# A change to a kernel

A Trainium2 kernel in Tile. Each change is traced through the code before it is run; then its result is given, and at the end why.

## The inputs

From the reference program:

~~~python
D_MODEL = 1024
BATCH = 1
SEQ = 512
DEPTH = 2
GRID_W = 64
CTX_LEN = 256
MIX_WIDTH = D_MODEL
RET_WIDTH = MIX_WIDTH // 2
POOL_WIDTH = MIX_WIDTH - RET_WIDTH
RET_HEADS = 4
RET_HEAD_DIM = RET_WIDTH // RET_HEADS
RET_CHUNK = 128
POOL_WINDOWS = (2, 4, 8, 16)
POOL_GROUPS = len(POOL_WINDOWS)
POOL_GROUP_DIM = POOL_WIDTH // POOL_GROUPS
IN_PROJ_WIDTH = 4 * RET_WIDTH + POOL_WIDTH
IN_PROJ_SPLITS = (RET_WIDTH, 2 * RET_WIDTH, 3 * RET_WIDTH, 4 * RET_WIDTH)
N_GROUPS = 4
EXPERTS_PER_GROUP = 8
N_EXPERTS = N_GROUPS * EXPERTS_PER_GROUP
TOP_K = 2
EXPERT_FF = D_MODEL // 2
MOE_BLOCK = 128
ROPE_BASE = 10000.0
NORM_EPS = 1e-6
kernel_name = "hybrid_retention_pool_hmoe_dit"
_drawn_inputs = setup_inputs
def setup_inputs(seed: int = 0) -> dict:
    key = jax.random.key(seed)
    ks = jax.random.split(key, 24)
    f32 = jnp.float32
    def nrm(k, shape, scale):
        return jax.random.normal(k, shape, f32) * scale
    gamma0 = 1.0 - 2.0 ** (-5.0 - np.arange(RET_HEADS, dtype=np.float32))
    logit0 = jnp.asarray(np.log(gamma0 / (1.0 - gamma0)), f32)
    return {
        "x": nrm(ks[0], (BATCH, SEQ, D_MODEL), 1.0),
        "c": nrm(ks[1], (BATCH, D_MODEL), 1.0),
        "ctx": nrm(ks[2], (BATCH, CTX_LEN, D_MODEL), 1.0),
        "c_ctx": nrm(ks[3], (D_MODEL,), 1.0),
        "ada_w": nrm(ks[4], (DEPTH, D_MODEL, 6 * D_MODEL), 0.5 * D_MODEL ** -0.5),
        "ada_b": nrm(ks[5], (DEPTH, 6 * D_MODEL), 0.02),
        "norm1_g": 1.0 + nrm(ks[6], (DEPTH, D_MODEL), 0.1),
        "w_in": nrm(ks[7], (DEPTH, D_MODEL, IN_PROJ_WIDTH), D_MODEL ** -0.5),
        "decay_fwd": logit0[None, :] + nrm(ks[8], (DEPTH, RET_HEADS), 0.05),
        "decay_bwd": logit0[None, :] + nrm(ks[9], (DEPTH, RET_HEADS), 0.05),
        "pool_w": nrm(ks[10], (DEPTH, POOL_GROUPS, POOL_GROUP_DIM, POOL_GROUP_DIM), POOL_GROUP_DIM ** -0.5),
        "pool_scale": 1.0 + nrm(ks[11], (DEPTH, POOL_WIDTH), 0.1),
        "w_out": nrm(ks[12], (DEPTH, MIX_WIDTH, D_MODEL), MIX_WIDTH ** -0.5),
        "norm2_g": 1.0 + nrm(ks[13], (DEPTH, D_MODEL), 0.1),
        "router_g_w": nrm(ks[14], (DEPTH, D_MODEL, N_GROUPS), D_MODEL ** -0.5),
        "router_g_b": nrm(ks[15], (DEPTH, N_GROUPS), 0.01),
        "router_e_w": nrm(ks[16], (DEPTH, D_MODEL, N_EXPERTS), D_MODEL ** -0.5),
        "router_e_b": nrm(ks[17], (DEPTH, N_EXPERTS), 0.01),
        "exp_w_gate": nrm(ks[18], (DEPTH, N_EXPERTS, D_MODEL, EXPERT_FF), D_MODEL ** -0.5),
        "exp_w_up": nrm(ks[19], (DEPTH, N_EXPERTS, D_MODEL, EXPERT_FF), D_MODEL ** -0.5),
        "exp_w_down": nrm(ks[20], (DEPTH, N_EXPERTS, EXPERT_FF, D_MODEL), EXPERT_FF ** -0.5),
        "final_norm_g": 1.0 + nrm(ks[21], (D_MODEL,), 0.1),
    }
def setup_inputs(seed=0):
    import zlib
    import numpy as np
    out = dict(_drawn_inputs(seed))
    spreads = {}
    factors = {'router_g_b': 32.017, 'router_e_b': 6.64}
    for name, (base, spread) in spreads.items():
        noise = np.random.default_rng([zlib.crc32(name.encode()), seed]).standard_normal(out[name].shape)
        drawn = base * np.exp(spread * noise) if base else spread * noise
        out[name] = __import__('jax').numpy.asarray(drawn.astype(out[name].dtype))
    for name, factor in factors.items():
        out[name] = (out[name] * factor).astype(out[name].dtype)
    return out
~~~

## The kernel

This version passes the check below. Parts that the changes do not touch are left out, as marked.

~~~python
import math
from contextlib import ExitStack
import concourse.bass as bass
import concourse.tile as tile
from concourse import mybir
from concourse._compat import with_exitstack
F32 = mybir.dt.float32
F16 = mybir.dt.float16
BF16 = mybir.dt.bfloat16
I32 = mybir.dt.int32
AF = mybir.ActivationFunctionType
ALU = mybir.AluOpType
AX = mybir.AxisListType
ET = mybir.EngineType
D = 1024
NLAT = 512
NCTX = 256
DEPTH = 2
H = 4
KC = 8
NE = 32
FF = 512
CAP = 96
WS = 64.0
IWS = 1.0 / WS
VS = 1024.0
# ... lines 27 to 39 stand in the diff
    pd = ctx.enter_context(tc.tile_pool(name="d", bufs=1, space=bass.MemoryType.DRAM))
# ... lines 41 to 46 stand in the diff
        return ps_.tile(shape, dt, name=name, tag="S")
    def P(shape, name="pt"):
        return pp.tile(shape, F32, name=name, tag="P")
    V, A, Q, T = nc.vector, nc.scalar, nc.gpsimd, nc.tensor
    modr = [pd.tile([4, 2, D], F32, name=f"modr{l}") for l in range(DEPTH)]
    xs = [pd.tile([6 * 128, D], F32, name=f"xs{l}") for l in range(DEPTH)]
    items = []
    def ada_item(l, s, c):
        return ("ada", l, s, c), a["ada_w"][l, :, s * 2048:(s + 1) * 2048].rearrange(
            "(p c) f -> p c f", c=KC)[:, c, :], [128, 2048]
# ... lines 57 to 59 left out
    def wout_item(l, n, hf):
        return ("wout", l, n, hf), a["w_out"][l, hf * 512:(hf + 1) * 512, n * 512:(n + 1) * 512].rearrange(
            "(c p) f -> p c f", p=128), [128, 4, 512]
    def exp_item(l, e, m, hf):
        if m < 2:
            src = a[("exp_w_gate", "exp_w_up")[m]][l, e, hf * 512:(hf + 1) * 512, :].rearrange(
                "(c p) f -> p c f", p=128)
            return ("exp", l, e, m, hf), src, [128, 4, 512]
# ... lines 68 to 83 stand in the diff
        if l:
            items += [ada_item(*q) for q in ada_pre]
        for n in range(20):
            mi, sub = divmod(n, 4)
            if sub < 2 and mi < 4:
                items.append(win_item(l, MATS[mi + 1], sub))
            if mi == 4 and sub >= 2:
# ... lines 91 to 103 stand in the diff
    def get(*key):
        assert items[st["ng"]][0] == key, (items[st["ng"]][0], key)
        if key not in raws:
            st["depth"] = max(st["depth"], 1)
            pump()
        t = raws.pop(key)
        st["ng"] += 1
        return t
    cf = pc.tile([128, a["cf"].shape[1]], F32, name="cf")
    cv = pc.tile([128, KC, 2], F32, name="cv")
    sel = pc.tile([128, KC, 32], F32, name="sel")
    x_src = a["x"][0]
    c_src = a["ctx"][0]
    def x_tile_src(i):
        return x_src[i * 128:(i + 1) * 128, :] if i < 4 else c_src[(i - 4) * 128:(i - 3) * 128, :]
    nc.sync.dma_start(out=cv, in_=a["cvec"])
    xt = []
    for j in range(3):
        t = G([128, 2, D], F32, "x")
        for i2 in range(2):
# ... lines 124 to 131 stand in the diff
        nonlocal o_
        r = cf[:, o_:o_ + n]
        o_ += n
# ... lines 135 to 145 stand in the diff
    par = pc.tile([128, a["par"].shape[1]], F32, name="par")
    nc.scalar.dma_start(out=par, in_=a["par"])
    rw = par[:, 0:2 * KC * 36].rearrange("p (l c n) -> p l c n", l=2, c=KC)
    rb = par[:, 576:576 + 72].rearrange("p (l n) -> p l n", l=2)
    psc = par[:, 648:656].rearrange("p (l g) -> p l g", l=2)
    dec = par[:, 656:672]
    V.memset(sel, 0.0)
# ... lines 153 to 172 stand in the diff
    V.tensor_scalar(u, dec, -1.0, None, op0=ALU.mult)
    V.tensor_tensor(u, u, dec, op=ALU.max)
    A.activation(u, u, AF.Exp, scale=-1.0)
    V.tensor_scalar(z, u, 2.0, None, op0=ALU.add)
    V.reciprocal(z, z)
    V.tensor_tensor(z, z, u, op=ALU.mult)
    V.tensor_tensor(z2, z, z, op=ALU.mult)
    V.memset(acc, 1.0 / 19.0)
    for n in range(17, 0, -2):
        V.tensor_tensor(acc, acc, z2, op=ALU.mult)
        V.tensor_scalar(acc, acc, 1.0 / n, None, op0=ALU.add)
    V.tensor_tensor(acc, acc, z, op=ALU.mult)
    V.tensor_scalar(lg, dec, 0.0, None, op0=ALU.min)
# ... lines 186 to 195 stand in the diff
    def ada_chunk(l, s, c):
        if c == 0:
            bt = W([128, 512], F32, "adab")
            nc.sync.dma_start(out=bt, in_=a["adab"][l, s])
            gt = W([128, 512], F32, "adag")
            nc.sync.dma_start(out=gt, in_=a["gm"][l, s])
            adaps[l, s] = (P([128, 512], "adap"), bt, gt)
        raw = get("ada", l, s, c)
        pt, bt, gt = adaps[l, s]
# ... lines 205 to 211 left out
        V.tensor_tensor(bt, pt, bt, op=ALU.add)
# ... lines 213 to 215 left out
        else:
            for j in range(4):
                sec = 2 * (s - 1) + j // 2
                nc.sync.dma_start(out=modr[l][sec, :, (j % 2) * 512:(j % 2 + 1) * 512],
                                  in_=bt[32 * j:32 * j + 2, :])
    def ada_columns():
        while ada_late:
            l, bt = ada_late.pop()
            for j in range(4):
                tp = P([128, 4, 32], "abp")
                for m in range(4):
# ... lines 227 to 234 stand in the diff
        sq = W([128, D], BF16, "sqj")
        ss = S([128, 1], F32, "ss")
        A.activation(sq, xin, AF.Square, accum_out=ss)
        V.tensor_scalar(ss, ss, 1.0 / D, EPS, op0=ALU.mult, op1=ALU.add)
        Q.tensor_tensor(ss, ss, mhalf[:, 0:1], op=ALU.pow)
        return ss
    def conv_half(t, hi, lo):
        A.activation(hi, t, AF.Copy, scale=WS)
        V.scalar_tensor_tensor(lo, t, WS, hi, op0=ALU.mult, op1=ALU.subtract)
# ... lines 244 to 247 left out
        hi, lo = convs[kind, l, g]
# ... lines 249 to 252 left out
        T.matmul(o, lhsT=lh, rhs=rh, start=first, stop=False)
        T.matmul(o, lhsT=lh, rhs=rl, start=False, stop=False)
        T.matmul(o, lhsT=ll, rhs=rh, start=False, stop=last)
    def split(hi, lo, src, eng=None):
        A.activation(hi, src, AF.Copy)
        (eng or V).tensor_tensor(lo, src, hi, op=ALU.subtract)
# ... lines 259 to 263 left out
        for v, t0, nt in SEGS:
# ... lines 265 to 276 left out
    def mod_flush(keep=0):
# ... lines 278 to 283 left out
        sc = abT[l][:, 8 + c, v:v + 1]
        sh = abT[l][:, c, v:v + 1]
        hi = hTh[:, c, :] if v == 0 else hTc[:, 0, c, :]
        lo = hTl[:, c, :] if v == 0 else hTc[:, 1, c, :]
# ... lines 288 to 298 left out
        for v, t0, nt in SEGS:
# ... lines 300 to 311 left out
    def proj_T(hT, wt, col, do_ctx=True, do_lat=True):
        hTh, hTl, hTc = hT
        hi, lo = wt
        sl = slice(col * 128, (col + 1) * 128)
        pl = pcx = None
        if do_lat:
            pl = P([128, 512], "pjl")
            for c in range(KC):
                mm3(pl, hi[:, c, sl], lo[:, c, sl], hTh[:, c, :], hTl[:, c, :], c == 0, c == KC - 1)
        if do_ctx:
            pcx = P([128, 512], "pjc")[:, 0:256]
            for c in range(KC):
                mm3(pcx, hi[:, c, sl], lo[:, c, sl], hTc[:, 0, c, :], hTc[:, 1, c, :], c == 0, c == KC - 1)
        return pl, pcx
    def proj_v(hT, wt, vt):
        hTh, hTl, hTc = hT
        hi, lo = wt
        sl = slice(256, 384)
        for t0, nt in ((0, 4), (4, 2)):
            pv = P([128, 4, 128], "pjv")
            for i in range(nt):
                for c in range(KC):
                    if t0 == 0:
                        ah, al = hTh[:, c, i * 128:(i + 1) * 128], hTl[:, c, i * 128:(i + 1) * 128]
                    else:
# ... lines 337 to 421 stand in the diff
            streams.append((544, 256, pcx, 512))
            Q.memset(p0[:, 520:544], 0.0)
            Q.memset(p0[:, 800:808], 0.0)
        else:
# ... lines 426 to 439 stand in the diff
    def pool_back(l, g, pf, mix, pwt):
        w = WINS[g]
        cur, p0, streams = pf
        for o, n, _, t0 in streams:
            hw = w // 2
            V.tensor_tensor(cur[:, o:o + hw], cur[:, o:o + hw], edge[:, g, 0:hw], op=ALU.mult)
# ... lines 446 to 450 left out
        for o, n, _, t0 in streams:
# ... lines 452 to 457 left out
    def mixer(l, hT, ctx_out):
        mix = (G([128, KC, 512], F16, "mixh"), G([128, KC, 512], F16, "mixl"),
# ... lines 460 to 463 left out
        def sub_work():
            n = next(steps)
            mi, sub = divmod(n, 4)
            if sub < 2 and mi < 4:
                conv_w("win", l, MATS[mi + 1], sub)
            if mi == 4 and sub >= 2:
# ... lines 470 to 484 stand in the diff
            pl, pcx = proj_T(hT, wt, g, do_ctx=ctx_out)
            fr = pool_front(l, g, pl, pcx)
            sub_work()
# ... lines 488 to 537 stand in the diff
        rt = Route(l, nt)
        h2 = []
        rows = []
        h2f_t = {}
        hb_t = {}
        pys = {}
        XS = {}
        def y_mm(i, n, chunks, last):
            hi, lo = wts[n]
            if (i, n) not in pys:
                pys[i, n] = [P([128, 512], "py"), 0]
            pyt, k = pys[i, n]
            for c in chunks:
                if i < 4:
                    ah, al = mh[:, c, i * 128:(i + 1) * 128], ml[:, c, i * 128:(i + 1) * 128]
                else:
                    ah, al = (mc[:, q, c, (i - 4) * 128:(i - 3) * 128] for q in range(2))
# ... lines 555 to 583 stand in the diff
            for q in range(2):
# ... lines 585 to 591 stand in the diff
            hb_t[i] = hbs
        def rt_mm(i):
            hbs = hb_t.pop(i)
            pr = P([128, 512], "prl")
            for c in range(KC):
                T.matmul(pr[:, 0:36], lhsT=hbs[c // 4][:, (c % 4) * 128:(c % 4 + 1) * 128], rhs=rw[:, l, c, :],
# ... lines 598 to 646 stand in the diff
    class Route:
        def __init__(self, l, nt):
            self.nt = nt
            self.tmp = G([128, nt, 220], F32, "rtmp")
            self.L = self.tmp[:, :, 0:36]
            self.oh = W([128, nt, 32], F16, "roh")
# ... lines 653 to 725 left out
        def overflow(self):
            nt = self.nt
            cnt = P([128, 512], "cnt")[:, 0:32]
            for j in range(nt):
                T.matmul(cnt, lhsT=ones16, rhs=self.oh[:, j, :], start=(j == 0), stop=(j == nt - 1))
            ov = self.ov
            nb, cu, cv_ = ov[:, 0], ov[:, 1], ov[:, 2]
            V.tensor_copy(cv_, cnt)
            V.tensor_scalar(nb, cv_, float(CAP), None, op0=ALU.is_gt)
            m = 2
            while m * CAP < nt * 128:
                V.scalar_tensor_tensor(nb, cv_, float(m * CAP), nb, op0=ALU.is_gt, op1=ALU.add)
                m += 1
            src, dst = nb, cu
            for k_ in (1, 2, 4, 8, 16):
                V.tensor_copy(dst[:, 0:k_], src[:, 0:k_])
                V.tensor_tensor(dst[:, k_:], src[:, k_:], src[:, 0:32 - k_], op=ALU.add)
                src, dst = dst, (cv_ if dst is cu else cu)
            self.nb, self.cum = nb, src
            V.tensor_copy(self.novi, src[0:1, 31:32])
# ... lines 746 to 749 left out
        xh = W([128, KC, CAP], F16, "xh")
# ... lines 751 to 768 left out
        sv = S([128, 8], F32, "sv")
        si = S([128, 1], I32, "si")
# ... lines 771 to 780 left out
        hi, lo = w
        xh, xl = xe
# ... lines 783 to 788 left out
        A.activation(sg, pg_, AF.Silu, scale=IWS)
        return sg
    def act_up(pu, sg):
        V.scalar_tensor_tensor(sg, pu, IWS, sg, op0=ALU.mult, op1=ALU.mult)
        at = W([128, 2, 4, CAP], F16, "at")
# ... lines 794 to 796 left out
    def down(w, at, sv, yt):
        hi, lo = w
        for n in range(2):
            pt = P([128, 512], "pdn")
# ... lines 801 to 803 left out
            A.activation(yt[0:CAP, n * 512:(n + 1) * 512], pt[0:CAP, :], AF.Copy, scale=sv[0:CAP, 1:2])
    def gate_rows(yg, sv, g2r, nv):
        if nv == 1:
            return [g2r[0:CAP, 0, n * 512:(n + 1) * 512] for n in range(2)]
        gs = []
        for n in range(2):
# ... lines 810 to 817 stand in the diff
    def scatter(l, yg, si, gs, eng):
        yt = yg[:, 0, :]
        for n in range(2):
            yn = yt[0:CAP, n * 512:(n + 1) * 512]
            eng.tensor_tensor(yn, yn, gs[n], op=ALU.mult)
        Q.indirect_dma_start(
# ... lines 824 to 826 left out
    def conv_e(l, e, m, hf):
        if hf == 0:
            shp = [128, KC, 512] if m < 2 else [128, 4, 1024]
            convs[l, e, m] = (G(shp, F16, "whi"), G(shp, F16, "wlo"))
        hi, lo = convs[l, e, m]
        t = get("exp", l, e, m, hf)
        k_ = 4 if m < 2 else 2
        conv_half(t, hi[:, k_ * hf:k_ * hf + k_, :], lo[:, k_ * hf:k_ * hf + k_, :])
        pump()
    def moe(l, h2, rt, nt):
        nv = 2 if nt > 4 else 1
        posm, v4 = rt.posm, rt.v4
        pes = {}
        def prep(e):
            pe = W([128, nt, CAP], F16, "pe")
            make_sel(pe, posm[:, :, e:e + 1], nt)
            pes[e] = pe
        def front_x(e):
            return gather(h2, pes[e], nt)
# ... lines 846 to 891 stand in the diff
        bc = pc.tile([128, 6], F32, name=f"bc{l}")
        eix = pc.tile([1, 1], I32, name=f"eix{l}")
        V.memset(bc[:, 0:1], -1.0)
        with tc.If(nov > 0):
            with tc.For_i(0, nov) as _i:
                V.tensor_scalar(bc[:, 0:1], bc[:, 0:1], 1.0, None, op0=ALU.add)
# ... lines 898 to 912 left out
                pb = W([128, nt, 1], F32, "pb2")
# ... lines 914 to 916 left out
                for q in range(4):
                    V.tensor_tensor(pm, v4[:, :, :, q], eqb, op=ALU.mult)
                    vf = W([128, nt], F32, "vf2")
                    V.tensor_reduce(vf, pm, axis=AX.X, op=ALU.add)
                    V.tensor_copy(vb[:, :, q], vf)
                pe = W([128, nt, CAP], F16, "pe")
                make_sel(pe, pb, nt)
# ... lines 924 to 930 stand in the diff
                    nm = ("exp_w_gate", "exp_w_up", "exp_w_down")[m]
                    rr, k_ = (512, 4) if m < 2 else (256, 2)
                    for hf in range(2):
                        raw = rawb.rearrange("p (c n) -> p c n", c=k_)
                        nc.sync.dma_start(out=raw, in_=a[nm][l, bass.ds(ev, 1), hf * rr:(hf + 1) * rr, :].rearrange(
# ... lines 936 to 944 left out
                yg = G([128, 2, D], F32, "ye")
                gs = gate_rows(yg, sv, g2r, nv)
                down(ws[2], at, sv, yg[:, 0, :])
                scatter(l, yg, si, gs, V)
# ... lines 949 to 961 stand in the diff
        if c % 4 == 3:
            conv_w("win", 0, 4, c // 4)
# ... lines 964 to 973 stand in the diff
        t = G([128, 2, D], F32, "x")
        for i2 in range(2):
            i = 2 * j + i2
            (nc.sync if i2 else nc.scalar).dma_start(out=t[:, i2, :], in_=xs[0][i * 128:(i + 1) * 128, :])
        xt.append(t)
    conv_w("win", 1, 4, 0)
    conv_w("win", 1, 4, 1)
    for q in ada_pre:
        ada_chunk(*q)
# ... lines 983 to 992 stand in the diff
    for i in range(4):
        xx = G([128, D], F32, "xf")
        (nc.sync if i % 2 else nc.scalar).dma_start(out=xx, in_=xs[1][i * 128:(i + 1) * 128, :])
        ss = rms(xx, i)
        V.scalar_tensor_tensor(xx, xx, ss, fg, op0=ALU.mult, op1=ALU.mult)
        (nc.sync if i % 2 else nc.scalar).dma_start(out=out[0, i * 128:(i + 1) * 128, :], in_=xx)
def _constants(np):
    f = np.float32
    p = np.arange(128)
    ident = np.eye(128, dtype=f)
    inv = (f(10000.0) ** (-np.arange(32, dtype=f) / f(32))).astype(f)
    t = np.arange(512)
    rows, cols = (t // 64).astype(f), (t % 64).astype(f)
# ... lines 1006 to 1008 left out
    cos, sin = np.cos(ang).astype(f), np.sin(ang).astype(f)
    sin = sin * np.where(blk % 2 == 0, f(-1), f(1))[:, None]
    edge = np.ones((4, 16), f)
    for g, w in enumerate(WINS):
        h = w // 2
        for i in range(h):
            edge[g, i] = f(w) / f(h + i)
# ... lines 1016 to 1030 stand in the diff
    f = np.float32
    o = {n: g[n] for n in ("x", "ctx", "ada_w", "pool_w", "w_out", "exp_w_gate", "exp_w_up", "exp_w_down")}
    o["cf"] = _constants(np)
    o["cvec"] = np.ascontiguousarray(
        np.stack([g["c"].reshape(128, KC), g["c_ctx"].reshape(128, KC)], axis=2))
    w = g["w_in"].reshape(DEPTH, D, 5, 4, 128)
# ... lines 1037 to 1071 left out
~~~

## The check

Each version is built for the chip and then run in the instruction-level simulator with its race detector on. The run must end, and the outputs must be finite and agree with the reference within bounds. A version can fail by a data race, a semaphore race, a deadlock, NaN or inf, wrong values, a read of memory that it has not written, or a refusal by the build. The simulator fills memory that was never written with NaN and refuses most reads of bytes that still belong to an earlier tile. Tile gives a tile its slot at its first write; tiles of one tag take their slots in the order in which the code first writes them, while other ready work may be reordered; a deadlock over slots is found when the kernel is built.

## Change 1, to the kernel above

~~~diff
--- before.py
+++ after.py
@@ -27,13 +27,15 @@
 EPS = 1e-6
 KSC = 128.0 ** -0.5
 WINS = (2, 4, 8, 16)
-NG_BUFS = 21
-C_LAT = [(0, 512)]
+NG = 14
+NR = 7
+CF0 = 491
 @with_exitstack
 def kernel_body(ctx: ExitStack, tc: tile.TileContext, a: dict, out: bass.AP):
     nc = tc.nc
     pc = ctx.enter_context(tc.tile_pool(name="const", bufs=1))
-    pg = ctx.enter_context(tc.tile_pool(name="g", bufs=NG_BUFS))
+    pg = ctx.enter_context(tc.tile_pool(name="g", bufs=NG))
+    prw = ctx.enter_context(tc.tile_pool(name="r", bufs=NR))
     pw = ctx.enter_context(tc.tile_pool(name="w", bufs=10))
     ps_ = ctx.enter_context(tc.tile_pool(name="s", bufs=4))
     pp = ctx.enter_context(tc.tile_pool(name="p", bufs=8, space=bass.MemoryType.PSUM))
@@ -41,6 +43,8 @@
     ctx.enter_context(tc.manual_schedule())
     def G(shape, dt, name):
         return pg.tile(shape, dt, name=name, tag="G")
+    def R(shape, dt, name):
+        return prw.tile(shape, dt, name=name, tag="R")
     def W(shape, dt, name="wt"):
         return pw.tile(shape, dt, name=name, tag="W")
     def S(shape, dt=F32, name="st"):
@@ -68,16 +72,12 @@
         src = a["exp_w_down"][l, e, hf * 256:(hf + 1) * 256, :].rearrange("(c p) f -> p c f", p=128)
         return ("exp", l, e, m, hf), src, [128, 2, 1024]
     MATS = [4, 0, 1, 2, 3]
-    ada_plan = [[], []]
-    ak = [(0, s, c) for s in (1, 2) for c in range(KC)] + [(1, 0, c) for c in range(KC)]
-    for n in range(20):
-        take = 2 if n < 4 else 1
-        ada_plan[0].append([ak.pop(0) for _ in range(take)])
-    assert not ak
-    ak = [(1, s, c) for s in (1, 2) for c in range(KC)]
-    ada_pre = [ak.pop(0) for _ in range(8)]
-    for n in range(20):
-        ada_plan[1].append([ak.pop(0)] if ak else [])
+    ak = [(0, s, c) for s in (1, 2) for c in range(KC)]
+    ada_plan = [[[ak.pop(0)] if ak else [] for _ in range(20)]]
+    ada_gap = [(1, 0, c) for c in range(KC)]
+    ada_pre = [(1, 1, c) for c in range(KC)]
+    ak = [(1, 2, c) for c in range(KC)]
+    ada_plan.append([[ak.pop(0)] if ak else [] for _ in range(20)])
     items += [ada_item(0, 0, c) for c in range(KC)]
     for l in range(DEPTH):
         items += [win_item(l, 4, 0), win_item(l, 4, 1)]
@@ -91,13 +91,17 @@
                 items.append(wout_item(l, 0, sub - 2))
             items += [ada_item(*q) for q in ada_plan[l][n]]
         items += [wout_item(l, 1, 0), wout_item(l, 1, 1)]
-        items += [exp_item(l, e, m, hf) for e in range(NE) for m in range(3) for hf in range(2)]
+        ex = [exp_item(l, e, m, hf) for e in range(NE) for m in range(3) for hf in range(2)]
+        items += ex[:2]
+        if l == 0:
+            items += [ada_item(*q) for q in ada_gap]
+        items += ex[2:]
     st = {"nl": 0, "ng": 0, "depth": 4}
     raws = {}
     def pump():
         while st["nl"] < len(items) and st["nl"] - st["ng"] < st["depth"]:
             key, src, shape = items[st["nl"]]
-            t = G(shape, F32, "raw")
+            t = R(shape, F32, "raw")
             nc.sync.dma_start(out=t, in_=src)
             raws[key] = t
             st["nl"] += 1
@@ -124,8 +128,8 @@
             (nc.sync if i2 else nc.scalar).dma_start(out=t[:, i2, :], in_=x_tile_src(2 * j + i2))
         xt.append(t)
         if j == 0:
-            nc.scalar.dma_start(out=cf[:, 0:585], in_=a["cf"][:, 0:585])
-    st["depth"] = 8
+            nc.scalar.dma_start(out=cf[:, 0:CF0], in_=a["cf"][:, 0:CF0])
+    st["depth"] = NR
     pump()
     o_ = 0
     def cslice(n):
@@ -135,11 +139,13 @@
         return r
     ident = cslice(128)
     edge = cslice(64).rearrange("p (g e) -> p g e", g=4)
-    iot = cslice(96)
+    iot = cslice(128)
     iot32 = cslice(32)
     tokv = cslice(6)
     oneadd = cslice(3)
-    dtab_f = cslice(256)
+    pcol = cslice(2)
+    dtab = cslice(128)
+    assert o_ == CF0
     cosT = cslice(512)
     sinT = cslice(512)
     assert o_ == a["cf"].shape[1]
@@ -153,20 +159,16 @@
     A.activation(sel[:, :, 0:2], cv, AF.Silu)
     ones_c = pc.tile([128, 1], F32, name="ones_c")
     V.memset(ones_c, 1.0 / 128.0)
-    mhalf = pc.tile([128, 4], F32, name="mhalf")
+    mhalf = pc.tile([128, 8], F32, name="mhalf")
     V.memset(mhalf, -0.5)
     ones16 = pc.tile([128, 128], F16, name="ones16")
     V.memset(ones16, 1.0)
     tri16 = pc.tile([128, 128], F16, name="tri16")
     dpos = pc.tile([128, 128], F32, name="dpos")
     dneg = pc.tile([128, 128], F32, name="dneg")
-    V.tensor_scalar(tri16, dtab_f[:, 128:256], 0.0, None, op0=ALU.is_gt)
-    V.tensor_scalar(dpos, dtab_f[:, 128:256], 0.0, None, op0=ALU.max)
-    V.tensor_scalar(dneg, dtab_f[:, 128:256], -1.0, 0.0, op0=ALU.mult, op1=ALU.max)
-    dt16 = pc.tile([128, 7, 128], F16, name="dt16")
-    for r in range(7):
-        V.tensor_scalar(dt16[:, r, :], dtab_f[:, 128:256], float((r - 3) * 128), None, op0=ALU.add)
-    dflat = dt16.rearrange("p r n -> p (r n)")
+    V.tensor_scalar(tri16, dtab, 0.0, None, op0=ALU.is_gt)
+    V.tensor_scalar(dpos, dtab, 0.0, None, op0=ALU.max)
+    V.tensor_scalar(dneg, dtab, -1.0, 0.0, op0=ALU.mult, op1=ALU.max)
     lg = pc.tile([128, 16], F32, name="lg")
     lgx = pc.tile([128, 4, 16], F32, name="lgx")
     u, z, z2, acc = (lgx[:, i, :] for i in range(4))
@@ -186,10 +188,14 @@
     V.scalar_tensor_tensor(lg, acc, -2.0, lg, op0=ALU.mult, op1=ALU.add)
     nlg = pc.tile([128, 16], F32, name="nlg")
     V.tensor_scalar(nlg, lg, -1.0, None, op0=ALU.mult)
-    lg256 = pc.tile([128, 16], F32, name="lg256")
-    V.tensor_scalar(lg256, lg, 256.0, None, op0=ALU.mult)
-    lg512 = pc.tile([128, 16], F32, name="lg512")
-    V.tensor_scalar(lg512, lg, 512.0, None, op0=ALU.mult)
+    lg128 = pc.tile([128, 16], F32, name="lg128")
+    V.tensor_scalar(lg128, lg, 128.0, None, op0=ALU.mult)
+    cdec = pc.tile([128, 16], F32, name="cdec")
+    A.activation(cdec, lg128, AF.Exp)
+    kdec = pc.tile([128, 16], F32, name="kdec")
+    for j in range(4):
+        V.tensor_scalar(kdec[:, 4 * j:4 * j + 4], lg[:, 4 * j:4 * j + 4], pcol[:, j % 2:j % 2 + 1], None, op0=ALU.mult)
+    A.activation(kdec, kdec, AF.Exp)
     abT = [pc.tile([128, 16, 2], F32, name=f"abT{l}") for l in range(DEPTH)]
     adaps = {}
     ada_late = []
@@ -227,8 +233,8 @@
                     T.transpose(tp[:, m, :], bt[32 * j:32 * j + 32, m * 128:(m + 1) * 128],
                                 ident[32 * j:32 * j + 32, 32 * j:32 * j + 32])
                 V.tensor_copy(abT[l][:, 4 * j:4 * j + 4, :], tp[:, :, 0:2])
-    def mod_rows(l, sec, nv=2):
-        t = G([128, nv, D], F32, "modrow")
+    def mod_rows(l, sec, nv=2, tmp_=True):
+        t = (R if tmp_ else G)([128, nv, D], F32, "modrow")
         nc.scalar.dma_start(out=t, in_=modr[l][sec, 0:nv].unsqueeze(0).to_broadcast([128, nv, D]))
         return t
     def rms(xin, i):
@@ -337,85 +343,130 @@
                         ah, al = hTc[:, 0, c, i * 128:(i + 1) * 128], hTc[:, 1, c, i * 128:(i + 1) * 128]
                     mm3(pv[:, i, :], ah, al, hi[:, c, sl], lo[:, c, sl], c == 0, c == KC - 1)
             A.activation(vt[:, t0:t0 + nt, :], pv[:, 0:nt, :], AF.Copy, scale=IWS)
-    def rope_out(pl, pcx, dst):
+    def rope_out(pl, pcx, dst, sc):
         if pl is not None:
             sw = W([128, 512], F32, "sw")
             for b in range(4):
-                A.activation(sw[32 * (b ^ 1):32 * (b ^ 1) + 32, :], pl[32 * b:32 * b + 32, :], AF.Copy, scale=IWS)
-            V.scalar_tensor_tensor(dst[:, 0:512], pl, IWS, cosT, op0=ALU.mult, op1=ALU.mult)
+                A.activation(sw[32 * (b ^ 1):32 * (b ^ 1) + 32, :], pl[32 * b:32 * b + 32, :], AF.Copy, scale=sc)
+            V.scalar_tensor_tensor(dst[:, 0:512], pl, sc, cosT, op0=ALU.mult, op1=ALU.mult)
             Q.tensor_tensor(sw, sw, sinT, op=ALU.mult)
             Q.tensor_tensor(dst[:, 0:512], dst[:, 0:512], sw, op=ALU.add)
         if pcx is not None:
-            A.activation(dst[:, 512:768], pcx, AF.Copy, scale=IWS)
-    def strips(l, h):
-        kf = l * 8 + h
-        kb = l * 8 + 4 + h
-        t = G([128, 896 + 640], F32, "strip")
-        F, Gs = t[:, 0:896], t[:, 896:1536]
-        A.activation(F[:, 0:384], dflat[:, 0:384], AF.Exp, scale=nlg[:, kb:kb + 1])
-        A.activation(F[:, 512:896], dflat[:, 512:896], AF.Exp, scale=lg[:, kf:kf + 1])
-        dg = W([128, 128], F32, "dg")
-        V.tensor_scalar(dg, dpos, lg[:, kf:kf + 1], None, op0=ALU.mult)
-        V.scalar_tensor_tensor(dg, dneg, lg[:, kb:kb + 1], dg, op0=ALU.mult, op1=ALU.add)
-        A.activation(F[:, 384:512], dg, AF.Exp)
-        V.tensor_tensor(F[:, 384:512], F[:, 384:512], ident, op=ALU.add)
-        A.activation(Gs, dflat[:, 256:896], AF.Exp, scale=lg[:, kf:kf + 1], bias=lg256[:, kf:kf + 1])
-        for m0, n in ((0, 512), (512, 128)):
-            g2 = W([128, 512], F32, "g2")
-            A.activation(g2[:, :n], dflat[:, 256 + m0:256 + m0 + n], AF.Exp, scale=nlg[:, kb:kb + 1],
-                         bias=lg512[:, kb:kb + 1])
-            Q.tensor_tensor(Gs[:, m0:m0 + n], Gs[:, m0:m0 + n], g2[:, :n], op=ALU.add)
-        return F, Gs
+            A.activation(dst[:, 512:768], pcx, AF.Copy, scale=sc)
     def mix_dst(mix, ch, t0, n):
         mh, ml, mc = mix
         if t0 == 0:
             return mh[:, ch, :], ml[:, ch, :]
         return mc[:, 0, ch, :], mc[:, 1, ch, :]
+    def r3(x):
+        return x.rearrange("p (t d) -> p t d", d=128)
+    def ret_tables(l, h):
+        kf, kb = l * 8 + h, l * 8 + 4 + h
+        t = W([128, 3, 128], F32, "dtb")
+        dm, qf, qb = t[:, 0], t[:, 1], t[:, 2]
+        V.tensor_scalar(dm, dpos, lg[:, kf:kf + 1], None, op0=ALU.mult)
+        V.scalar_tensor_tensor(dm, dneg, lg[:, kb:kb + 1], dm, op0=ALU.mult, op1=ALU.add)
+        A.activation(dm, dm, AF.Exp)
+        A.activation(qf, iot, AF.Exp, scale=lg[:, kf:kf + 1], bias=lg[:, kf:kf + 1])
+        A.activation(qb, iot, AF.Exp, scale=nlg[:, kb:kb + 1], bias=lg128[:, kb:kb + 1])
+        V.tensor_tensor(dm, dm, ident, op=ALU.add)
+        return t
+    def ret_k(job):
+        l, h, kt = job["l"], job["h"], job["kt"]
+        kf, kb = l * 8 + h, l * 8 + 4 + h
+        rt1 = job["rt1"] = R([128, 2, 768], F32, "kfb")
+        for t0, nt in ((0, 4), (4, 2)):
+            pk = P([128, 512], "pk")
+            for i in range(nt):
+                T.transpose(pk[:, i * 128:(i + 1) * 128], kt[:, (t0 + i) * 128:(t0 + i + 1) * 128], ident)
+            sl, n = slice(t0 * 128, (t0 + nt) * 128), nt * 128
+            A.activation(rt1[:, 0, sl], pk[:, :n], AF.Copy, scale=kdec[:, kf:kf + 1])
+            V.tensor_scalar(rt1[:, 1, sl], pk[:, :n], kdec[:, kb:kb + 1], None, op0=ALU.mult)
+    def ret_kv(job):
+        l, h, vt, rt1, co = job["l"], job["h"], job["vt"], job["rt1"], job["ctx_out"]
+        kf, kb = l * 8 + h, l * 8 + 4 + h
+        f, b = r3(rt1[:, 0, :]), r3(rt1[:, 1, :])
+        sg_ = job["st"] = R([128, 10, 128], F32, "state")
+        pA, pB, pC = P([128, 4, 128], "pkv"), P([128, 4, 128], "pkv"), P([128, 4, 128], "pkv")
+        for dst, k_, t in ((pA[:, 0], f, 4), (pA[:, 1], b, 5), (pA[:, 2], f, 5), (pA[:, 3], b, 4),
+                           (pB[:, 0], f, 0), (pC[:, 0], b, 3), (pB[:, 1], f, 1), (pC[:, 1], b, 2),
+                           (pB[:, 2], f, 2), (pC[:, 2], b, 1)):
+            T.matmul(dst, lhsT=k_[:, t, :], rhs=vt[:, t, :], start=True, stop=True)
+        V.tensor_copy(sg_[:, 0:2], pA[:, 0:2])
+        add = [(pA[:, 2], pA[:, 3])] + [(pB[:, i], pC[:, i]) for i in range(3)]
+        for k_, (af, ab) in enumerate(add):
+            V.scalar_tensor_tensor(sg_[:, 2 * k_ + 2], sg_[:, 2 * k_], cdec[:, kf:kf + 1], af,
+                                   op0=ALU.mult, op1=ALU.add)
+            V.scalar_tensor_tensor(sg_[:, 2 * k_ + 3], sg_[:, 2 * k_ + 1], cdec[:, kb:kb + 1], ab,
+                                   op0=ALU.mult, op1=ALU.add)
     def ret_scores(job):
-        qt, kt, vt, gt, i0, n, lst = job["qt"], job["kt"], job["vt"], job["gt"], job["i0"], job["n"], job["lst"]
-        po = P([128, 512], "po")
-        pend = []
-        def flush(keep):
-            while len(pend) > keep:
-                idx, jt, sw = pend.pop(0)
-                T.matmul(po[:, :n], lhsT=vt[:, jt, :], rhs=sw[:, :n], start=(idx == 0),
-                         stop=(idx == len(lst) - 1))
-        for idx, (jt, strip) in enumerate(lst):
-            pst = P([128, 512], "pS")
-            T.matmul(pst[:, :n], lhsT=kt[:, jt * 128:(jt + 1) * 128], rhs=qt[:, i0:i0 + n], start=True, stop=True)
-            sw = W([128, 512], F32, "sw2")
-            V.scalar_tensor_tensor(sw[:, :n], pst[:, :n], KSC, strip, op0=ALU.mult, op1=ALU.mult)
-            pend.append((idx, jt, sw))
-            flush(2)
-        flush(0)
-        sq = W([128, 512], F32, "osq")
-        A.activation(sq[:, :n], po[:, :n], AF.Square)
-        og = W([128, 512], F32, "og")
-        V.tensor_tensor(og[:, :n], po[:, :n], gt[:, i0:i0 + n], op=ALU.mult)
-        job["sq"], job["og"] = sq, og
+        qt, kt, rt1 = job["qt"], job["kt"], job["rt1"]
+        dtb = job["dtb"]
+        job["sw"] = []
+        for t0, nt in job["segs"]:
+            pst = P([128, 4, 128], "pS")
+            for i in range(nt):
+                sl = slice((t0 + i) * 128, (t0 + i + 1) * 128)
+                T.matmul(pst[:, i, :], lhsT=kt[:, sl], rhs=qt[:, sl], start=True, stop=True)
+            sw = W([128, 4, 128], F32, "sw2")
+            V.tensor_tensor(sw[:, 0:nt], pst[:, 0:nt], dtb[:, 0:1].to_broadcast([128, nt, 128]), op=ALU.mult)
+            job["sw"].append(sw)
+        for d, t0, nt in ((0, 0, 4), (1, 0, 4), (0, 5, 1), (1, 4, 1)):
+            if t0 >= 4 and len(job["segs"]) < 2:
+                continue
+            sl = slice(t0 * 128, (t0 + nt) * 128)
+            Q.tensor_tensor(r3(rt1[:, d, sl]), r3(qt[:, sl]), dtb[:, 1 + d:2 + d].to_broadcast([128, nt, 128]),
+                            op=ALU.mult)
+    def ret_o(job):
+        vt, gt, rt1, sg_ = job["vt"], job["gt"], job["rt1"], job["st"]
+        job["sq"], job["og"] = [], []
+        for (t0, nt), sw in zip(job["segs"], job["sw"]):
+            po = P([128, 512], "po")
+            for i in range(nt):
+                t = t0 + i
+                sl = slice(t * 128, (t + 1) * 128)
+                if t < 4:
+                    terms = [(0, 2 + 2 * t), (1, 9 - 2 * t)]
+                else:
+                    terms = [(0, 0)] if t == 5 else [(1, 1)]
+                o = po[:, i * 128:(i + 1) * 128]
+                T.matmul(o, lhsT=vt[:, t, :], rhs=sw[:, i, :], start=True, stop=False)
+                for q, (d, k_) in enumerate(terms):
+                    T.matmul(o, lhsT=sg_[:, k_, :], rhs=rt1[:, d, sl], start=False, stop=(q == len(terms) - 1))
+            n = nt * 128
+            sq = W([128, 512], F32, "osq")
+            A.activation(sq[:, :n], po[:, :n], AF.Square)
+            og = W([128, 512], F32, "og")
+            V.tensor_tensor(og[:, :n], po[:, :n], gt[:, t0 * 128:t0 * 128 + n], op=ALU.mult)
+            job["sq"].append(sq)
+            job["og"].append(og)
     def ret_mean(job):
-        nb_ = job["n"] // 128
-        sq = job["sq"]
+        job["rs"] = []
         pm = P([128, 512], "pm")
-        for i in range(nb_):
-            T.matmul(pm[:, i:i + 1], lhsT=sq[:, i * 128:(i + 1) * 128], rhs=ones_c, start=True, stop=True)
-        rs = S([128, 4], F32, "rs4")
-        V.tensor_scalar(rs[:, :nb_], pm[:, :nb_], EPS, None, op0=ALU.add)
-        Q.tensor_tensor(rs[:, :nb_], rs[:, :nb_], mhalf[:, :nb_], op=ALU.pow)
+        for (t0, nt), sq in zip(job["segs"], job["sq"]):
+            for i in range(nt):
+                T.matmul(pm[:, t0 + i:t0 + i + 1], lhsT=sq[:, i * 128:(i + 1) * 128], rhs=ones_c,
+                         start=True, stop=True)
+        nt = sum(n for _, n in job["segs"])
+        rs = S([128, 6], F32, "rs4")
+        V.tensor_scalar(rs[:, :nt], pm[:, :nt], EPS, None, op0=ALU.add)
+        Q.tensor_tensor(rs[:, :nt], rs[:, :nt], mhalf[:, :nt], op=ALU.pow)
         job["rs"] = rs
     def ret_out(job):
-        n, og, rs = job["n"], job["og"], job["rs"]
-        pr = P([128, 512], "prs")
-        for i in range(n // 128):
-            T.transpose(pr[:, i * 128:(i + 1) * 128], rs[:, i:i + 1].to_broadcast([128, 128]), ident)
-        V.tensor_tensor(og[:, :n], pr[:, :n], og[:, :n], op=ALU.mult)
-        hi, lo = mix_dst(job["mix"], job["h"], job["i0"], n)
-        split(hi, lo, og[:, :n], Q)
+        rs = job["rs"]
+        for (t0, nt), og in zip(job["segs"], job["og"]):
+            pr = P([128, 512], "prs")
+            for i in range(nt):
+                T.transpose(pr[:, i * 128:(i + 1) * 128], rs[:, t0 + i:t0 + i + 1].to_broadcast([128, 128]), ident)
+            n = nt * 128
+            V.tensor_tensor(og[:, :n], pr[:, :n], og[:, :n], op=ALU.mult)
+            hi, lo = mix_dst(job["mix"], job["h"], t0 * 128, n)
+            split(hi, lo, og[:, :n], Q)
     def pool_front(l, g, pl, pcx):
         w = WINS[g]
         nt = 808 if pcx is not None else 528
         pb = G([128, 2, 808], F32, "pb")
-        p0, s1, s2 = G([128, 808], F32, "p0"), pb[:, 0, :], pb[:, 1, :]
+        p0, s1, s2 = R([128, 808], F32, "p0"), pb[:, 0, :], pb[:, 1, :]
         streams = [(8, 512, pl, 0)]
         Q.memset(p0[:, 0:8], 0.0)
         if pcx is not None:
@@ -426,14 +477,14 @@
             Q.memset(p0[:, 520:528], 0.0)
         for o, n, src, _ in streams:
             A.activation(p0[:, o:o + n], src, AF.Copy, scale=IWS)
-        Q.tensor_tensor(s1[:, 1:nt], p0[:, 0:nt - 1], p0[:, 1:nt], op=ALU.add)
+        V.tensor_tensor(s1[:, 1:nt], p0[:, 0:nt - 1], p0[:, 1:nt], op=ALU.add)
         cur, oth = s1, s2
         lo_, hi_ = 1, nt
         k_ = 2
         while k_ < w:
             d = k_ // 2
             lo_, hi_ = lo_ + d, hi_ - d
-            Q.tensor_tensor(oth[:, lo_:hi_], cur[:, lo_ - d:hi_ - d], cur[:, lo_ + d:hi_ + d], op=ALU.add)
+            V.tensor_tensor(oth[:, lo_:hi_], cur[:, lo_ - d:hi_ - d], cur[:, lo_ + d:hi_ + d], op=ALU.add)
             cur, oth = oth, cur
             k_ *= 2
         return cur, p0, streams
@@ -470,15 +521,6 @@
                 conv_w("wout", l, 0, sub - 2)
             for q in ada_plan[l][n]:
                 ada_chunk(*q)
-        def ret_jobs(h, qk, vg, strip):
-            F, Gs = strip
-            base = dict(qt=qk[0], kt=qk[1], vt=vg[0], gt=vg[1], mix=mix, h=h)
-            js = [dict(base, i0=0, n=512, lst=[(jt, F[:, 384 - 128 * jt:896 - 128 * jt]) for jt in range(4)] +
-                       [(4 + t, Gs[:, 128 - 128 * t:640 - 128 * t]) for t in range(2)])]
-            if ctx_out:
-                js.append(dict(base, i0=512, n=256,
-                               lst=[(4 + t, F[:, 384 - 128 * t:640 - 128 * t]) for t in range(2)]))
-            return js
         wt = convs.pop(("win", l, 4))
         backs = []
         for g in range(4):
@@ -488,50 +530,46 @@
             backs.append((l, g, fr, mix, pwt))
             if len(backs) > 2:
                 pool_back(*backs.pop(0))
-        jobs = []
-        late = []
+        segs = ((0, 4), (4, 2)) if ctx_out else ((0, 4),)
+        job = None
         for h in range(H):
             wt = convs.pop(("win", l, h))
             qkt = G([128, 2, 768], F32, "qk")
             vgt = G([128, 2, 768], F32, "vg")
             qt, kt = qkt[:, 0, :], qkt[:, 1, :]
-            vt, gt = vgt[:, 0, :].rearrange("p (t d) -> p t d", t=6), vgt[:, 1, :]
-            pl, pcx = proj_T(hT, wt, 0, do_ctx=ctx_out)
-            if jobs:
-                ret_scores(jobs[0])
-            rope_out(pl, pcx, qt)
-            if late:
-                ret_out(late.pop())
+            vt, gt = r3(vgt[:, 0, :]), vgt[:, 1, :]
+            prev = job
+            job = dict(l=l, h=h, qt=qt, kt=kt, vt=vt, gt=gt, mix=mix, segs=segs, ctx_out=ctx_out)
+            pl, pcx = proj_T(hT, wt, 1)
+            if prev:
+                ret_o(prev)
+            rope_out(pl, pcx, kt, IWS * KSC)
             sub_work()
             if backs:
                 pool_back(*backs.pop(0))
-            pl, pcx = proj_T(hT, wt, 1)
-            if jobs and ctx_out:
-                ret_scores(jobs[1])
-            rope_out(pl, pcx, kt)
-            if jobs:
-                ret_mean(jobs[0])
-            sub_work()
-            proj_v(hT, wt, vt)
-            strip = strips(l, h)
-            if jobs:
-                ret_out(jobs[0])
-            if jobs and ctx_out:
-                ret_mean(jobs[1])
-                late.append(jobs[1])
+            pl, pcx = proj_T(hT, wt, 0, do_ctx=ctx_out)
+            if prev:
+                ret_mean(prev)
+            rope_out(pl, pcx, qt, IWS)
+            ret_k(job)
+            job["dtb"] = ret_tables(l, h)
             sub_work()
             if backs:
                 pool_back(*backs.pop(0))
+            proj_v(hT, wt, vt)
+            if prev:
+                ret_out(prev)
+            sub_work()
             pl, pcx = proj_T(hT, wt, 3, do_ctx=ctx_out)
+            ret_kv(job)
+            ret_scores(job)
             A.activation(gt[:, 0:512], pl, AF.Silu, scale=IWS)
             if ctx_out:
                 A.activation(gt[:, 512:768], pcx, AF.Silu, scale=IWS)
             ada_columns()
             sub_work()
-            jobs = ret_jobs(h, (qt, kt), (vt, gt), strip)
-        jobs += late
-        return mix, jobs
-    def out_and_route(l, mix, jobs, nt):
+        return mix, job
+    def out_and_route(l, mix, job, nt):
         mh, ml, mc = mix
         nv = 2 if nt > 4 else 1
         wts = [convs.pop(("wout", l, 0))]
@@ -555,29 +593,34 @@
                 k += 1
                 mm3(pyt, ah, al, hi[:, c, :], lo[:, c, :], k == 1, k == KC)
             pys[i, n][1] = k
-        def load_x(i):
+        def load_x(j):
             xx = G([128, 2, D], F32, "xr")
-            nc.scalar.dma_start(out=xx[:, 0, :],
-                                in_=x_tile_src(i) if l == 0 else xs[0][i * 128:(i + 1) * 128, :])
-            XS[i] = xx
+            src = (x_src, c_src)[j // 2][(j % 2) * 256:(j % 2) * 256 + 256, :] if l == 0 else \
+                xs[0][j * 256:(j + 1) * 256, :]
+            nc.scalar.dma_start(out=xx, in_=src.rearrange("(t p) d -> p t d", p=128))
+            XS[j] = xx
         def resid(i, n, eng):
             v = 0 if i < 4 else 1
             pyt = pys.pop((i, n))[0]
-            xx = XS[i][:, 0, :]
+            xx = XS[i // 2][:, i % 2, :]
             tmp = W([128, 512], F32, "ytmp")
             V.tensor_tensor(tmp, pyt, rows[0][:, v, n * 512:(n + 1) * 512], op=ALU.mult)
             eng.tensor_tensor(xx[:, n * 512:(n + 1) * 512], xx[:, n * 512:(n + 1) * 512], tmp, op=ALU.add)
         def norm2(i):
             v = 0 if i < 4 else 1
-            xh = XS.pop(i)
-            xx, h2f = xh[:, 0, :], xh[:, 1, :]
+            xx = XS[i // 2][:, i % 2, :]
             ss = rms(xx, i)
             nc.sync.dma_start(out=xs[l][i * 128:(i + 1) * 128, :], in_=xx)
-            V.scalar_tensor_tensor(h2f, xx, ss, rows[2][:, v, :], op0=ALU.mult, op1=ALU.mult)
-            V.tensor_tensor(h2f, h2f, rows[1][:, v, :], op=ALU.add)
             ht = h2[i // 2]
-            split(ht[:, 0, i % 2, :], ht[:, 1, i % 2, :], h2f, Q)
-            h2f_t[i] = h2f
+            hs = []
+            for n in range(2):
+                sl = slice(n * 512, (n + 1) * 512)
+                hf_ = W([128, 512], F32, "h2f")
+                V.scalar_tensor_tensor(hf_, xx[:, sl], ss, rows[2][:, v, sl], op0=ALU.mult, op1=ALU.mult)
+                V.tensor_tensor(hf_, hf_, rows[1][:, v, sl], op=ALU.add)
+                split(ht[:, 0, i % 2, sl], ht[:, 1, i % 2, sl], hf_, Q)
+                hs.append(hf_)
+            h2f_t[i] = hs
         def rt_tr(i):
             h2f = h2f_t.pop(i)
             hbs = []
@@ -585,7 +628,7 @@
                 pt = P([128, 4, 128], "h2p")
                 for m in range(4):
                     c = 4 * q + m
-                    T.transpose(pt[:, m, :], h2f[:, c * 128:(c + 1) * 128], ident)
+                    T.transpose(pt[:, m, :], h2f[q][:, m * 128:(m + 1) * 128], ident)
                 hb = W([128, 512], F32, "h2T")
                 (A.copy if q else V.tensor_copy)(hb, pt.rearrange("p m n -> p (m n)"))
                 hbs.append(hb)
@@ -598,49 +641,44 @@
                          start=(c == 0), stop=(c == KC - 1))
             V.tensor_tensor(rt.L[:, i, :], pr[:, 0:36], rb[:, l, :], op=ALU.add)
         first = [4, 5, 6, 7, 0, 1, 2]
-        load_x(0)
         rows.append(mod_rows(l, 0, nv))
-        ret_scores(jobs[0])
-        if len(jobs) > 1:
-            ret_out(jobs[2])
-            ret_scores(jobs[1])
+        for j in range(nt // 2):
+            load_x(j)
+        ret_o(job)
+        y_mm(0, 0, first, False)
+        ret_mean(job)
+        ada_columns()
         conv_w("wout", l, 1, 0)
-        y_mm(0, 0, first, False)
-        ada_columns()
-        ret_mean(jobs[0])
-        if len(jobs) > 1:
-            ret_mean(jobs[1])
+        y_mm(1, 0, first, False)
+        ret_out(job)
         conv_w("wout", l, 1, 1)
         wts.append(convs.pop(("wout", l, 1)))
+        y_mm(2, 0, first, False)
         rows.append(mod_rows(l, 1, nv))
         rows.append(mod_rows(l, 2, nv))
         h2 += [G([128, 2, 2, D], F16, f"h2_{j}") for j in range(nt // 2)]
-        y_mm(1, 0, first, False)
-        ret_out(jobs[0])
-        if len(jobs) > 1:
-            ret_out(jobs[1])
-        y_mm(0, 1, first, False)
+        for i in range(nt):
+            y_mm(i, 0, [3] if i < 3 else range(KC), True)
+            resid(i, 0, Q)
+        conv_e(l, 0, 0, 0)
+        conv_e(l, 0, 0, 1)
         for i in range(nt):
             lastt = i == nt - 1
-            if i + 1 < nt:
-                load_x(i + 1)
-            y_mm(i, 0, [3] if i < 2 else range(KC), True)
+            y_mm(i, 1, range(KC), True)
             if i >= 2:
                 rt_mm(i - 2)
             if lastt:
                 rt.batch(0, nt - 2)
-            resid(i, 0, V if lastt else Q)
-            if i == nt - 2:
-                conv_e(l, 0, 0, 0)
-            y_mm(i, 1, [3] if i == 0 else range(KC), True)
-            if i == nt - 2:
-                conv_e(l, 0, 0, 1)
             resid(i, 1, V if lastt else Q)
             if i >= 1:
                 rt_tr(i - 1)
             norm2(i)
         rt_mm(nt - 2)
         rt.positions()
+        if l == 0:
+            for q in ada_gap:
+                ada_chunk(*q)
+            ada_columns()
         rt_tr(nt - 1)
         rt_mm(nt - 1)
         return h2, rt
@@ -810,8 +848,8 @@
             sl = slice(n * 512, (n + 1) * 512)
             gn = yg[0:CAP, 1, sl]
             gc = W([128, 512], F32, "gc")[0:CAP, :]
-            A.activation(gn, g2r[0:CAP, 0, sl], AF.Copy, scale=sv[0:CAP, 4:5])
-            A.activation(gc, g2r[0:CAP, 1, sl], AF.Copy, scale=sv[0:CAP, 5:6])
+            Q.tensor_tensor(gn, g2r[0:CAP, 0, sl], sv[0:CAP, 4:5].to_broadcast([CAP, 512]), op=ALU.mult)
+            Q.tensor_tensor(gc, g2r[0:CAP, 1, sl], sv[0:CAP, 5:6].to_broadcast([CAP, 512]), op=ALU.mult)
             Q.tensor_tensor(gn, gn, gc, op=ALU.add)
             gs.append(gn)
         return gs
@@ -846,46 +884,51 @@
         def front_v(e):
             pe = pes.pop(e)
             return slot_vals(pe, lambda i: v4[:, i, e, :], nt)
-        st["depth"] = 7
+        st["depth"] = NR
         early = rt.late
         rt.batch(nt - 2, nt)
         rt.positions()
         prep(0)
-        conv_e(l, 0, 1, 0)
+        for m in (1, 2):
+            conv_e(l, 0, m, 0)
+            conv_e(l, 0, m, 1)
         xe = front_x(0)
-        conv_e(l, 0, 1, 1)
         rt.values(early)
         rt.values(rt.late)
-        sv, si = front_v(0)
-        rt.overflow()
-        g2r = mod_rows(l, 3, nv)
+        g2r = mod_rows(l, 3, nv, False)
+        sv = None
         for e in range(NE):
             nx = e + 1 < NE
-            if not nx:
-                st["depth"] = 6
+            if e == NE - 2:
+                st["depth"] = NR - 1
             if nx:
                 prep(e + 1)
+            yg = G([128, 2, D], F32, "ye")
+            if sv is not None:
+                gs = gate_rows(yg, sv, g2r, nv)
             pgt = P([128, 4, CAP], "pgate")
             gate_up(convs.pop((l, e, 0)), xe, pgt)
-            conv_e(l, e, 2, 0)
-            conv_e(l, e, 2, 1)
             sg = act_gate(pgt)
             if nx:
                 conv_e(l, e + 1, 0, 0)
+                conv_e(l, e + 1, 0, 1)
             put = P([128, 4, CAP], "pup")
             gate_up(convs.pop((l, e, 1)), xe, put)
             at = act_up(put, sg)
+            if sv is None:
+                sv, si = front_v(e)
+                rt.overflow()
+                gs = gate_rows(yg, sv, g2r, nv)
             if nx:
-                conv_e(l, e + 1, 0, 1)
+                conv_e(l, e + 1, 1, 0)
                 xe = front_x(e + 1)
-                conv_e(l, e + 1, 1, 0)
-            yg = G([128, 2, D], F32, "ye")
-            gs = gate_rows(yg, sv, g2r, nv)
+                conv_e(l, e + 1, 1, 1)
             down(convs.pop((l, e, 2)), at, sv, yg[:, 0, :])
             scatter(l, yg, si, gs, Q if nx else V)
             if nx:
                 sv, si = front_v(e + 1)
-                conv_e(l, e + 1, 1, 1)
+                conv_e(l, e + 1, 2, 0)
+                conv_e(l, e + 1, 2, 1)
         _, vals = nc.values_load_multi_w_load_instructions(
             rt.novi[0:1, 0:1], engines=mybir.ALL_ENGINES, min_val=0, max_val=16)
         nov = vals[0]
@@ -924,7 +967,7 @@
                 xe = gather(h2, pe, nt)
                 sv, si = slot_vals(pe, lambda i: vb[:, i, :], nt)
                 ws = []
-                rawb = G([128, 2048], F32, "raw")
+                rawb = R([128, 2048], F32, "raw")
                 for m in range(3):
                     shp = [128, KC, 512] if m < 2 else [128, 4, 1024]
                     hi, lo = G(shp, F16, "whi"), G(shp, F16, "wlo")
@@ -949,13 +992,13 @@
     rev32 = pc.tile([128, 32], F32, name="rev32")
     V.tensor_scalar(rev32, iot32, -1.0, 32.0, op0=ALU.mult, op1=ALU.add)
     iot1 = pc.tile([128, CAP], F16, name="iot1")
-    V.tensor_scalar(iot1, iot, 1.0, None, op0=ALU.add)
+    V.tensor_scalar(iot1, iot[:, 0:CAP], 1.0, None, op0=ALU.add)
     norm_in_place(xt)
     xT = x_transpose(xt)
     for c in range(KC):
         ada_chunk(0, 0, c)
     ada_columns()
-    nc.scalar.dma_start(out=cf[:, 585:1609], in_=a["cf"][:, 585:1609])
+    nc.scalar.dma_start(out=cf[:, CF0:], in_=a["cf"][:, CF0:])
     hT = alloc_hT()
     for c in range(KC):
         modulate(0, hT, xT[0, c], 0, c, True)
@@ -964,10 +1007,9 @@
     for c in range(KC):
         modulate(0, hT, xT[1, c], 1, c, True)
     mod_flush()
-    st["depth"] = 6
-    mix, jobs = mixer(0, hT, True)
     st["depth"] = 4
-    h2, rt = out_and_route(0, mix, jobs, 6)
+    mix, job = mixer(0, hT, True)
+    h2, rt = out_and_route(0, mix, job, 6)
     moe(0, h2, rt, 6)
     xt = []
     for j in range(3):
@@ -983,10 +1025,9 @@
     norm_in_place(xt)
     hT = alloc_hT()
     x_transpose_mod(1, xt, hT)
-    st["depth"] = 6
-    mix, jobs = mixer(1, hT, False)
     st["depth"] = 4
-    h2, rt = out_and_route(1, mix, jobs, 4)
+    mix, job = mixer(1, hT, False)
+    h2, rt = out_and_route(1, mix, job, 4)
     moe(1, h2, rt, 4)
     fg = G([128, D], F32, "fg")
     nc.scalar.dma_start(out=fg, in_=a["fng"].unsqueeze(0).to_broadcast([128, D]))
@@ -1016,15 +1057,16 @@
         for i in range(1, h):
             edge[g, 16 - i] = f(w) / f(h + i)
     edge = np.broadcast_to(edge.reshape(1, 64), (128, 64))
-    iot = np.broadcast_to(np.arange(96, dtype=f)[None], (128, 96))
+    iot = np.broadcast_to(np.arange(128, dtype=f)[None], (128, 128))
     iot32 = np.broadcast_to(np.arange(32, dtype=f)[None], (128, 32))
     tokv = (np.arange(6)[None, :] * 128 + p[:, None] + 1).astype(f)
     oneadd = np.zeros((128, 3), f)
     q = p // 32
     oneadd[:, 0] = (q >= 2)
     oneadd[:, 2] = (q < 2)
-    dt = (np.arange(256)[None, :] - p[:, None] - 128).astype(f)
-    return np.concatenate([ident, edge, iot, iot32, tokv, oneadd, dt, cos, sin], axis=1).astype(f)
+    pcol = np.stack([127 - p, p], axis=1).astype(f)
+    dt = (np.arange(128)[None, :] - p[:, None]).astype(f)
+    return np.concatenate([ident, edge, iot, iot32, tokv, oneadd, pcol, dt, cos, sin], axis=1).astype(f)
 def _arrays(inputs):
     import numpy as np
     g = {k: np.ascontiguousarray(v) for k, v in inputs.items()}
~~~

### Trace

1. Hunks in diff order.
- Pool split: G goes from 21 to 14 slots, new R has 7.
- Ada items are re-planned, with `ada_gap` placed after `ex[:2]`.
- Raw loads move to R, and the first depth becomes NR.
- The `cf` layout changes, with CF0=491.
- `dt16`, `lg256` and `lg512` go; `lg128`, `cdec` and `kdec` come.
- `mod_rows` uses R or G.
- `rope_out` gains `sc`.
- Retention strips become chunked states: R `kfb` and `state`, W `dtb`, PSUM `pk`, `pkv`, `pS`, `po`.
- `p0` moves to R, and the pool sums move from Q to V.
- Mixer order changes.
- `out_and_route` uses paired `xr` loads and W `h2f`.
- `gate_rows` moves to Q, and the `moe` order changes.
- `rawb` moves to R, depths change, and `_constants` follows.

2. Constant layout. 128+64+128+32+6+3+2+128 = 491, which agrees with `assert o_ == CF0`. `np.concatenate([ident, edge, iot, iot32, tokv, oneadd, pcol, dt, cos, sin])` has the same order. `iot1` takes `iot[:, 0:CAP]`. cosT and sinT come from the later `cf[:, CF0:]` load, issued before the mixer reads them. These agree.

3. Item order against consumption.
- Layer 0 mixer: one ada per step for n=0..15 (s=1, then s=2).
- Then wout 1, experts (0,0,0) and (0,0,1), eight gap chunks, and the remaining experts.
- The code calls `conv_e(l,0,0,0)`, `conv_e(l,0,0,1)`, then `ada_gap`, then in `moe` m=1 and m=2, then e+1 with m=0,1,2. This is the item order.
- Layer 1: `ada_pre` (1,1,c), then plan (1,2,c).
- The h body calls `sub_work` four times and the pool body four times in all: 20 steps.
- abT[1] is filled by the `ada_columns()` after the gap, before `x_transpose_mod(1, ...)`.
No assertion in `get` trips.

4. Retention arithmetic.
- Forward: `kdec` uses pcol 127-p, and `qf` is exp(lg·(i+1)). The total is i+128-p, the distance from the previous chunk.
- Backward: p + (128-i), also right.
- The j%2 choice maps columns 0-3 forward and 4-7 backward per layer, matching kf and kb.
- States: sg[0]=f4, sg[1]=b5, sg[2]=c·f4+f5, sg[3]=c·b5+b4, sg[4]=c·sg2+f0, sg[5]=c·sg3+b3, up to 8 and 9.
- Latent t reads 2+2t and 9-2t: t=0 gives 2 and 9; t=3 gives 8 and 3. Context 5 reads sg[0], context 4 reads sg[1].
- The removed code put context at distance i+256-j ahead and 512+j-i behind, which is the same chain. Its diagonal also added `ident`.
- KSC now sits on kt through `IWS * KSC`, so it scales scores and states alike.
The values agree.

5. Are bytes read before being written? `ret_scores` rewrites rt1 for both directions on chunks 0-3, then (0,5,1) and (1,4,1) when context is out. `ret_o` reads only those. Layer 1 leaves q context unwritten, and the `len(job["segs"]) < 2` skip avoids it. K is projected with context in both layers. The rewriting on Q follows `ret_kv`'s PE reads, and Tile orders that hazard. No unwritten read appears.

6. PSUM accumulation. In `ret_o` each 128-column group opens with start=True and closes before the next opens in the same bank. The Trainium skill's PSUM page says a start clears the bank's bits and not its data, so closed columns survive. `pA`, `pB`, `pC` and `pS` use single-matmul groups. Banks at `ret_kv` and `ret_scores`: pl, pcx, adap, three pkv and two pS make 8 of 8. In `out_and_route`, three held `py` banks with adap, pm or prs fit too.

7. R slots inside the mixer.
- Pool phase: depth 4 plus at most three p0 = 7.
- Head phase: 4 raws, one remaining p0 and `kfb`; later `kfb` and `state` = 6. `ret_o(prev)` precedes the next `ret_k`, so the pair never doubles.
- `out_and_route`: 4 + 2 + first modrow = 7. After `ret_o`, 4 + 3 rows = 7.
- `moe` raises depth to 7 only after the last `norm2`. Dropping it at e==NE-2 leaves 6 raws plus `rawb`.

8. Layer 0 mixer entry. Depth is still 7 through the ada chunks and `conv_w("win", 0, 4, 1)`. If both pump (those lines are left out), items 10 to 16 hold all seven R slots, and `st["depth"] = 4` frees none. p0 of g=0 is then an eighth tile. Is there a cycle? Item 10 is released by `conv_half` on A and V. That sits behind the p0 copy on A, and its G tiles come after `pb`, which needs p0. That path cannot free a slot.

9. The same `sub_work` at n=0 also runs `ada_chunk(0,1,0)`. It opens W and PSUM tiles, loads on `nc.sync`, and consumes raw item 11 in the left-out lines. The visible ones suggest `sel` matmuls into `adap` on PE. PE has finished `proj_T(g=0)` and does not wait on p0; `V.tensor_tensor(bt, pt, bt)` belongs to the end of the section. No raw is pumped ahead of p0, because outstanding stays above 4. So PE can release item 11, and p0 takes that slot. After n=0 five raws remain: 5 + p0(0) + p0(1) = 7. After n=1: 4 + 3 = 7. Layer 1 enters with at most 6, and 6 + 1 = 7. The cycle of step 8 opens, provided ada reads its raw on PE only.

10. G slots.
- h=0: hT 3, mix 3, win 2, next win 2, qk 1 and pb 2 = 13 without the pool weight, whose allocation is unseen. A `pool_back` comes before vg is written.
- `out_and_route`: mix 3, second wout 2, xr 3, expert 2, h2 3, rtmp 1 = 14. The first wout is done after the n=0 loop.
- `moe`: h2 3, g2r 1, rtmp 1, weights 6, ye 2 = 13.
W at its fullest, with og, osq, ada pair, sw and dtb, stays within 10. S holds two old and two new `sv`/`si` at most.

11. Operand legality. `gate_rows` on Q reads SBUF only. The Q multiply in `ret_scores` has SBUF operands, while its PSUM multiply is on V with one PSUM input. The `kdec` scalars are [128,1] columns, and two pointer operands on an activation are allowed by the Trainium skill. `yg[:,1]` is written by `gate_rows` before `scatter` reads it; with nv=1 the slices come from g2r.

12. Weighing. Nothing certain fails. The riskiest access is p0's first write at layer 0 entry with seven raws held; `ada_chunk(*q)` in `sub_work` is the line that should free one. A second risk is G at exactly 14. The forecast is a pass, with a slot deadlock at build as the main alternative.

Verdict before the run: it passes the check (chance of passing: 66 in 100).

### Result

The version passed the check.

## Why change 1 passed

A near version deadlocked:

~~~text
DeadlockException: Deadlock detected!
Tile raw_16490 (needed by I-16307, BassTileConditionalBlock from kernel.py::938) is waiting for a slot of tag 'R' of pool 'r' (bufs=7); all of that tag's slots are held by raw_15645, raw_15766, raw_15770, raw_15877, raw_15987, raw_16042, raw_16046.
If the tiles on a line above must be live at the same time, raise bufs= for their tag or give some of them another tag.
  line 1110, in kernel: with tile.TileContext(nc) as tc:
~~~

From that version to this one:

~~~diff
--- before.py
+++ after.py
@@ -900,5 +900,5 @@
         for e in range(NE):
             nx = e + 1 < NE
-            if not nx:
+            if e == NE - 2:
                 st["depth"] = NR - 1
             if nx:
~~~

The place where the near version blocked is `rawb = R([128, 2048], F32, "raw")`, inside the `tc.If(nov > 0)` block. R has seven slots, `NR = 7`, and `pump()` keeps `depth` raws loaded ahead. The raws pumped past layer 0's last expert are layer 1's `win_item(l, 4, 0)`, `win_item(l, 4, 1)` and then `ada_pre` chunks. They are consumed by `conv_w("win", 1, 4, 0)` and later calls, all after the block.

In this version every `conv_e` in the last pass, e = NE-1, stands under `if nx`, so nothing is taken there and a lower depth has no effect. The near version set `NR - 1` there, after e = NE-2 had refilled to seven. Its message fits: `raw_16490`, needed by a `BassTileConditionalBlock`, waits while seven raws hold every R slot. That these are two win halves and five ada chunks is likely; the message prints names only.

With `if e == NE - 2`, that pass makes six `conv_e` calls under depth 6. The first `get` takes seven to six with no reload; each later one goes six, five, six. Six raws plus `rawb` fill seven slots. The rule, that a tile waits until a slot of its tag is free, comes from the message; the counts come from the code.

On a chip. No chip run of this version is shown, and a pass in the simulator leaves that open.

The trace in hindsight. The deciding sentence is in step 7: "Dropping it at e==NE-2 leaves 6 raws plus `rawb`". It is right, but gives neither the six `conv_e` calls nor why one pass later is too late. Step 12 instead ranked `p0` at mixer entry as riskiest; the near run blocked at `rawb`.

Step 1 is false in "the first depth becomes NR": `st` still starts at 4, and the later 8 becomes `NR` = 7. The R sums printed recount correctly.

Steps 8 and 9 rest on left-out pumping and ada lines, and step 10 on unseen pool-weight and `hT` allocations; its W bound is stated without a sum. The pass settles that no slot deadlock arises there, but not which engine frees the raw.

To carry over. When prefetched tiles share a tag with a tile needed inside a conditional block and can fill that tag's slots, lower the prefetch depth before the last calls that take a tile, then count the slots still held on entry to the block.
